# A change to a kernel

A Trainium2 kernel in raw Bass. Each change is traced through the code before it is run; then its result is given, and at the end why.

## The inputs

From the reference program:

~~~python
D_MODEL = 1024
BATCH = 1
SEQ = 512
DEPTH = 4
N_MIXERS = 3
N_MLA_LAYERS = (DEPTH + 2) // 3
N_SWA_LAYERS = (DEPTH + 1) // 3
N_FOX_LAYERS = DEPTH // 3
BLOCK = 128
NEG_INF = -1e30
RMS_EPS = 1e-6
LN_EPS = 1e-5
DEEPNORM_ALPHA = (2 * DEPTH) ** 0.25
DEEPNORM_BETA = (8 * DEPTH) ** -0.25
MLA_HEADS = 16
MLA_NOPE_DIM = 64
MLA_ROPE_DIM = 32
MLA_V_DIM = 64
MLA_Q_RANK = 384
MLA_KV_RANK = 256
ROPE_THETA = 10000.0
MLA_WIDTH = MLA_HEADS * MLA_V_DIM
MLA_IN = MLA_Q_RANK + MLA_KV_RANK + MLA_ROPE_DIM + MLA_WIDTH
SWA_Q_HEADS = 16
SWA_KV_HEADS = 4
SWA_GROUP = SWA_Q_HEADS // SWA_KV_HEADS
SWA_HEAD_DIM = 64
WINDOW = 128
SWA_WIDTH = SWA_Q_HEADS * SWA_HEAD_DIM
SWA_KV_WIDTH = SWA_KV_HEADS * SWA_HEAD_DIM
SWA_IN = 2 * SWA_WIDTH + 2 * SWA_KV_WIDTH
FOX_HEADS = 16
FOX_HEAD_DIM = 64
FOX_WIDTH = FOX_HEADS * FOX_HEAD_DIM
FOX_IN = 4 * FOX_WIDTH + FOX_HEADS
DEPTH_2 = 1
HEAD_DIM = 64
MIX_WIDTH = D_MODEL
GROUP_WIDTH = MIX_WIDTH // 4
CONV_WIDTH = 3
IDX_HEADS = 8
def setup_inputs(seed=0):
    out = dict(first_inputs(seed))
    for name, value in second_inputs(seed + 1).items():
        if name != "x":
            out[name + "_2"] = value
    return out
def setup_inputs(seed=0):
    import zlib
    import numpy as np
    out = dict(_drawn_inputs(seed))
    spreads = {}
    factors = {'mla_q_norm': 8.0, 'mla_kv_norm': 8.0, 'swa_sinks': 7.72, 'g_ple_2': 23.548}
    for name, (base, spread) in spreads.items():
        noise = np.random.default_rng([zlib.crc32(name.encode()), seed]).standard_normal(out[name].shape)
        drawn = base * np.exp(spread * noise) if base else spread * noise
        out[name] = jnp.asarray(drawn.astype(out[name].dtype))
    for name, factor in factors.items():
        out[name] = (out[name] * factor).astype(out[name].dtype)
    return out
~~~

## The kernel

This version passes the check below. Parts that the changes do not touch are left out, as marked.

~~~python
from contextlib import ExitStack
import numpy as np
import concourse.bass as bass
from concourse import mybir
F32 = mybir.dt.float32
F32R = mybir.dt.float32r
I32 = mybir.dt.int32
ALU = mybir.AluOpType
ACT = mybir.ActivationFunctionType
P = 128
S = 512
T = S // P
D = 1024
KD = D // P
# ... lines 15 to 19 left out
BIG = 1e32
HD = 64
HEADS = 16
GROUP = 4
ROPE = 32
# ... lines 25 to 38 left out
RAW = 3
LEAD = 3
UNIT = 1024
CAUSAL_KEYS = [128, 256, 384, 512]
# ... lines 43 to 54 left out
def plan_units(w):
# ... lines 56 to 64 left out
    def mla(j):
# ... lines 66 to 70 left out
            tile("gate", w_in, QR + KVR + ROPE + i * P)
# ... lines 72 to 74 left out
        def rope(g):
# ... lines 76 to 111 left out
    tile("gate", swa, D + 512)
# ... lines 113 to 116 left out
        tile("gate", swa, D + 512 + i * P)
# ... lines 118 to 131 left out
        tile("gate", fox, 3 * D + HEADS + (i + 1) * P)
# ... lines 133 to 170 left out
def build(nc, w, consts, out):
    units = plan_units(w)
    ctx = ExitStack()
    with ctx:
        def sb(name, shape, dt=F32):
# ... lines 176 to 179 left out
        OTh, OTl = sb("OTh", [P, KD, S], F32R), sb("OTl", [P, KD, S], F32R)
# ... lines 181 to 190 left out
        ident, ident_r = sb("ident", [P, P]), sb("ident_r", [P, P], F32R)
# ... lines 192 to 212 left out
        banks = ctx.enter_context(nc.psum_tensor("banks", [P, 8, S], F32))
        bank = [banks[:, i, :] for i in range(8)]
# ... lines 215 to 266 left out
        ident_round, sel_done = sem("ident_round"), sem("sel_done")
# ... lines 268 to 273 left out
        ps_done, ps_free = sem("ps_done"), sem("ps_free")
        pnb, pexp, pinv, pnorm = sem("pnb"), sem("pexp"), sem("pinv"), sem("pnorm")
        pt_done, pt_free = sem("pt_done"), sem("pt_free")
# ... lines 277 to 282 left out
        class Count:
            def __init__(self):
                self.u = 0
                self.g = 0
                self.hi = 0
                self.tmp = 0
                self.head = 0
                self.tile = 0
                self.xt = 0
                self.src = 0
                self.own = 0
                self.cp = self.sq = self.vec = self.idx = self.aug = self.sg = 0
                self.pair = self.sch = self.tch = self.spill = self.back = self.inv = 0
                self.early = False
                self.dev = 0
                self.ln = 0
# ... lines 299 to 302 left out
        for u, unit in enumerate(units):
            slot_at[u % RAW] += 16 * len(unit[3])
            raw_at.append(slot_at[u % RAW])
            n_fix += 2 * unit[4]
            fix_at.append(n_fix)
# ... lines 308 to 314 left out
        class Head:
            def __init__(self, q, k, rows, vb, v, keys, scale, bias, dst, gate=None, sink=None, sel=False, packed=0):
                self.q, self.k, self.rows, self.vb, self.v, self.keys, self.scale = q, k, rows, VV[vb], v, keys, scale
                self.bias, self.dst, self.gate, self.sink, self.sel, self.p0 = bias, dst, gate, sink, sel, packed
                self.window = keys is WINDOW_KEYS
                self.at = [sum(keys[:t]) for t in range(T)]
                self.pn = [256, 256, 256, 128] if self.window else [512, 384, 256, 128]
                self.pt = [0, self.pn[0], self.pn[0] + self.pn[1] + 128, self.pn[0] + self.pn[1]]
            def score(self, b, t):
                return SB[b][:, self.at[t]:self.at[t] + self.keys[t]]
            def tiles(self, j):
                return range(j, min(j + 2, T) if self.window else T)
        class Pair:
            def __init__(self, q, k, vb, va, keys, scale, bias, dst, gate=None, sinks=None, rope=None, aug=None, sel=False):
                self.rope, self.aug, self.sel = rope, aug, sel
                self.q, self.k, self.vb, self.va, self.keys, self.scale = q, k, VV[vb], va, keys, scale
                self.bias, self.dst, self.gate, self.sinks = bias, dst, gate, sinks
# ... lines 332 to 344 stand in the diff
                ts = next(ts for ts in self.s_chunks if t in ts)
                return sum(self.keys[u] for u in ts[:ts.index(t)])
            def tiles(self, j):
                return range(j, min(j + 2, T) if self.window else T)
            def t_width(self, js):
                return sum(self.pn[j] for j in js)
        def causal(h):
            return lambda t: zmask[:, S - CAUSAL_KEYS[t]:S]
        def mla_pairs():
            return [Pair(3 + i % 2, i % 3, i // 2 % 2, [(i % 2 * 2 + x) * HD for x in range(2)], CAUSAL_KEYS, MLA_SCALE,
                         lambda t, x: zmask[:, S - CAUSAL_KEYS[t]:S], (OTh, OTl, MLA_OUT[i]), gate=i,
                         rope=(QKl if i % 2 else QKh)[:, 5 + i // 2 % 2, :]) for i in range(HEADS // 2)]
        def swa_pairs():
            return [Pair(4 + i % 4, i // 2, 0, [i // 2 * HD] * 2, WINDOW_KEYS, SCALE,
                         lambda t, x: misc[:, 256 + 256 * x + (128 if t == 0 else 0):512 + 256 * x],
                         (OTh, OTl, i), gate=i, sinks=(2 * i, 2 * i + 1)) for i in range(HEADS // 2)]
        def aug_q(g):
            return (QKl if g % 2 else QKh)[:, 6, :]
        def aug_k(g, odd):
            if odd:
                return (OTl if g % 2 else OTh)[:, 5, :]
            return (QKl if g % 2 else QKh)[:, 7, :]
        def fox_pairs():
            return [Pair(i % 3, 3 + i % 3, i // 2 % 2, [(i % 2 * 2 + x) * HD for x in range(2)], CAUSAL_KEYS, SCALE,
                         lambda t, x: zmask[:, S - CAUSAL_KEYS[t]:S], (OTh, OTl, i), gate=i,
                         aug=(aug_q(i // 2), aug_k(i // 2, i % 2), i // 2)) for i in range(HEADS // 2)]
        def rel_pairs():
            return [Pair(p, 4 + p, 1 - p // 2, [(p % 2 * 2 + x) * HD for x in range(2)], CAUSAL_KEYS, SCALE,
                         lambda t, x, p=p: G[:, (2 * p + x + 4) % 8, S - CAUSAL_KEYS[t]:S],
                         (OTh, OTl, (6, 7, 4, 5)[p]), sel=p >= 2) for p in range(4)]
        SEL = [None, misc[:, 0:256], misc[:, 256:640], misc[:, 640:1152]]
        WORK = SEL
        SEL_R = [None, OTl[:, 4, 0:256], OTh[:, 4, 0:384], OTh[:, 5, :]]
        RELU = [PB[:, S * i:S * i + S] for i in range(4)]
        IW = PB[HD:HD + IDX_HEADS, 0:S]
        CONV_A, CONV_H, CONV_Y = PB[:, 2048:2560], PB[:, 2574:3088], PB[:, 3104:3616]
        POOL_B = [PB[:, 2048:2576], PB[:, 2576:3104], PB[:, 3104:3632]]
        POOL_W = [PB[:, 3840 + P * c:3840 + P * (c + 1)] for c in range(2)]
        FZ, FA, FE = (AB[:, 5120 + T * HEADS * i:5120 + T * HEADS * (i + 1)] for i in range(3))
        FT = AB[:, 5312:5312 + T * HEADS].rearrange("p (t h) -> p t h", t=T)
        TRI = PB[:, 3584:4096]
# ... lines 386 to 393 left out
        ff_dst = [(QKh, QKl, m) if m < 8 else (OTh, OTl, m - 8) for m in range(KF_A)]
        ff_dst += [(QKh, QKl, m) for m in range(KF - KF_A)]
        GAINS = [(qg[:, :, 0:3], w["mla_q_norm"]), (qg[:, :, 3:5], w["mla_kv_norm"])]
        CONSTANTS = [(sink[:, :], w["swa_sinks"][0].partition_broadcast(P)),
# ... lines 398 to 401 left out
        def _(pe):
# ... lines 403 to 416 left out
            def begin(n=0):
                g = c.g + n
                if g in place:
                    return bank[place[g]]
                if g >= 2:
                    pe.wait_ge(bank_free[g % 2], g // 2)
                return bank[PROJ + g % 2]
# ... lines 424 to 426 left out
            def released():
                gone.append((grp, c.g))
            woven = []
            def weave():
                if woven:
                    woven[-1]()
            opened = []
            def columns(part, lo, hi, first, last, low_at=0):
# ... lines 435 to 437 left out
                for n, (wt, xt) in enumerate(((h, XTh), (h, XTl), (l, XTh))):
                    if n == 2 and low_at:
                        pe.wait_ge(lo_done, low_at)
                    for k in range(nk):
                        mm = nc.tensor.matmul(o, wt[:, k, :], xt[:, k, lo:hi], start=first and n == 0 and k == 0,
                                              stop=last and n == 2 and k == nk - 1, skip_group_check=True)
                        if last and (n * nk + k) % 3 == 2 and n * nk + k < 3 * nk - 1:
                            weave()
                return mm
            def tile(name, n0=0):
                if opened:
                    part, done = opened.pop(0)
# ... lines 450 to 498 left out
            def value_half(parts, half):
                o = begin()
                for t in (2 * half, 2 * half + 1):
                    ts = slice(t * P, (t + 1) * P)
                    for n, (xt, low) in enumerate(((XTh, 0), (XTl, 0), (XTh, 1))):
                        if n == 2 and t == 0:
                            pe.wait_ge(lo_done, c.u)
                        for k in range(KD):
                            mm = nc.tensor.matmul(o[:, 256 * (t % 2):256 * (t % 2) + 256], xt[:, k, ts], parts[k // 4][low][:, k % 4, :],
# ... lines 508 to 516 left out
            def attention(heads, between=None):
                a0 = c.head
                def scores(i):
                    hd, a = heads[i], a0 + i
                    r = slice(0, hd.rows)
                    if a in ready:
                        groups_stored(pe, ready[a])
                    if hd.rows == HD + 2 and i % 2 == 0 and i != 2:
                        pe.wait_ge(aug_in[i % 4 // 2], 16 * (4 * (i // GROUP) + (0 if i % 4 else 8)))
                    for t in (0, 2, 1, 3):
                        if t != 2 and a:
                            pe.wait_ge(s_free, 3 * (a - 1) + S_BANK[t] + 1)
                        ts = slice(t * P, (t + 1) * P)
                        ks = slice((t + 1) * P - hd.keys[t], (t + 1) * P)
                        mm = three(bank[S_BANK[t]][:, S_COL[t]:S_COL[t] + hd.keys[t]],
                                   QKh[r, hd.q, ts], QKl[r, hd.q, ts], QKh[r, hd.k, ks], QKl[r, hd.k, ks], True, True)
                        if t:
                            mm.then_inc(s_done, 1)
                def turn(i):
                    hd, a = heads[i], a0 + i
                    pe.wait_ge(p_done, a + 1)
                    for j in (0, 1, 3, 2):
                        if j != 3 and a:
                            pe.wait_ge(t_free, 3 * (a - 1) + j + 1)
                        for t in hd.tiles(j):
                            col = hd.at[t] + j * P - ((t + 1) * P - hd.keys[t])
                            o = (hd.pn[1] if j == 3 else 0) + (t - j) * P
                            mm = nc.tensor.transpose(bank[PT_BANK[j]][:, o:o + P], SB[a % 2][:, col:col + P], ident[:, :])
                        if j != 1:
                            mm.then_inc(t_done, 1)
                def mix(i):
# ... lines 548 to 552 left out
                    for j in range(T):
                        mm = nc.tensor.matmul(o[0:HD, j * P:j * P + hd.pn[j]], hd.vb[:, j, hd.v:hd.v + HD],
# ... lines 555 to 557 left out
                scores(0)
                for i in range(len(heads)):
                    if i + 1 < len(heads):
                        scores(i + 1)
                    if between:
                        between(i)
                    turn(i)
                    if i:
                        mix(i - 1)
                mix(len(heads) - 1)
                c.head += len(heads)
# ... lines 569 to 574 stand in the diff
                    pr = pairs[i]
                    if ch == 0 and a0 + i in ready_q:
                        groups_stored(pe, ready_q[a0 + i])
                    if ch == 0 and a0 + i in ready_rope:
# ... lines 579 to 586 stand in the diff
                    for t in pr.s_chunks[ch]:
                        ts, ks, cols = at(t)
# ... lines 589 to 595 stand in the diff
                    if pr.sel:
                        pe.wait_ge(ident_round, 1)
                        pe.wait_ge(sel_done, max(pr.s_chunks[ch]))
                    for t in pr.s_chunks[ch]:
                        ts, ks, cols = at(t)
                        if pr.aug:
# ... lines 602 to 618 stand in the diff
                def turn(i, x, ch):
                    if i < 0 or ch >= len(pairs[i].t_chunks):
                        return
                    pr, a = pairs[i], a0 + i
# ... lines 623 to 628 stand in the diff
                            col = pr.at[t] + j * P - ((t + 1) * P - pr.keys[t])
                            mm = nc.tensor.transpose(bank[4 + c.tch % 2][:, o:o + P], SBP[a % 2][x][:, col:col + P], ident[:, :])
                            o += P
                    mm.then_inc(pt_done, 1)
                    c.tch += 1
                def mix(i):
                    if i < 0:
                        return
                    pr, a = pairs[i], a0 + i
# ... lines 638 to 640 left out
                    pe.wait_ge(pt_free, t_first[i] + 2 * len(pr.t_chunks))
                    for j in range(T):
                        for x in range(2):
                            mm = nc.tensor.matmul(o[HD * x:HD * x + HD, j * P:j * P + pr.pn[j]],
                                                  pr.vb[:, j, pr.va[x]:pr.va[x] + HD],
# ... lines 646 to 649 left out
                def step(i, n):
                    if n == 0:
                        turn(i, 0, 0)
                    elif n == 1:
                        turn(i, 0, 1)
                    elif n == 2:
                        scores(i + 2, 0)
                    elif n == 3:
                        turn(i, 0, 2)
                    elif n == 4:
                        turn(i, 1, 0)
                    elif n == 5:
                        scores(i + 2, 1)
                    elif n == 6:
                        turn(i, 1, 1)
                    elif n == 7:
                        turn(i, 1, 2)
# ... lines 667 to 672 stand in the diff
                        def next_step():
                            if len(todo) >= points[0]:
                                step(i, todo.pop(0))
                            points[0] -= 1
                        ahead(0)
                        step(i, todo.pop(0))
                        step(i, todo.pop(0))
                        woven.append(next_step)
                        ahead(1)
                        ahead(2)
                        woven.pop()
                    for n in todo:
# ... lines 685 to 691 stand in the diff
            def half_step(k, t, half, src, part, first, last):
                ah, al = src(k, slice(t * P, (t + 1) * P))
                hs = slice(half * S, (half + 1) * S)
                return three(bank[2 * t + half][:, :], ah, al, part[0][:, 0, hs], part[1][:, 0, hs], first, last)
            def row_step(k, t, src, part, first, last):
                for half in range(2):
                    mm = half_step(k, t, half, src, part, first, last)
                return mm
# ... lines 700 to 704 left out
            def out_ahead(name, src, k, chunk_at=None):
                pe.wait_ge(ps_free, c.sch)
# ... lines 707 to 710 left out
                begun.append(unit(name))
                for t in range(2):
                    for half in range(2):
                        half_step(k, t, half, src, begun[k], k == 0, False)
                        if half if k == 1 else t == 0:
                            weave()
            def out_rows(name, n, src, first=True, last=True, turned=None, turn_at=None, chunk_at=None, early=None):
# ... lines 718 to 721 left out
                for k in range(n - held):
# ... lines 723 to 728 left out
                    for t in range(T):
                        if ahead and t < 2:
                            continue
                        if paired and k == 0 and t == 2:
                            pe.wait_ge(pt_free, c.tch)
# ... lines 734 to 736 left out
                    gone.append(mid(mm))
# ... lines 738 to 746 left out
                def turn(n_row):
                    turn_tile(ROWS[n_row], turned)
                for n_row, t in enumerate(ROWS):
                    for i in range(held):
                        if n_row == 0:
                            parts.append(unit(name))
                        mm = row_step(n - held + i, t, src, parts[i], False, i == held - 1)
                        if n_row == T - 1 and i < held - 1:
                            gone.append(mid(mm))
# ... lines 756 to 758 left out
                        if (n_row, i) in turn_at:
                            turn(turn_at[n_row, i])
                gone.append((y_done, c.tile))
                pe.wait_ge(xt_lo, at0 + 4)
                early(turn)
                pe.wait_ge(xt_lo, c.xt)
            def turn_tile(t, src, ready=None):
# ... lines 766 to 770 left out
                for half in range(2):
                    for i in range(4):
                        ch = 4 * half + i
                        mm = nc.tensor.transpose(bank[2 * t + half][:, i * P:(i + 1) * P],
                                                 src(t)[:, ch * P:(ch + 1) * P], ident[:, :])
                    mm.then_inc(xt_done, 1)
                    c.xt += 1
            def of(*tiles):
                return lambda k, ts: (tiles[0][:, k, ts], tiles[1][:, k, ts])
            def mla(j):
# ... lines 781 to 792 left out
                tile("gate")
                tile("gate")
                def query(p):
                    h, l = unit("q_up")
                    o = begin()
                    for k in range(3):
                        mm = three(o[:, :], h[:, k, :], l[:, k, :], OTh[:, k, :], OTl[:, k, :], k == 0, k == 2)
                        if k < 2:
                            weave()
                    end(mm)
                    released()
                    ready_q[c.pair + p] = c.g
                    weave()
                def rope(g):
                    h, l = unit("q_rope")
# ... lines 808 to 814 stand in the diff
                kv = []
                def keys(g):
                    kv.append(unit("kv_up"))
                    h, l = kv[-1]
                    for x in range(2):
                        o = begin()
                        for k in range(2):
                            mm = three(o[:, :], h[:, k, x * P:(x + 1) * P], l[:, k, x * P:(x + 1) * P],
                                       OTh[:, 3 + k, :], OTl[:, 3 + k, :], k == 0, k == 1)
                        end(mm)
                    ready_q[c.pair + 2 * g] = c.g
                def vals(g):
                    h, l = kv[-1]
                    for half in range(2):
                        o = begin()
                        for t in (2 * half, 2 * half + 1):
                            ts = slice(t * P, (t + 1) * P)
                            for k in range(2):
                                mm = three(o[:, 256 * (t % 2):256 * (t % 2) + 256], OTh[:, 3 + k, ts], OTl[:, 3 + k, ts],
# ... lines 834 to 837 left out
                def fill(i, pos):
                    if i == -2:
                        if pos == 0:
                            pe.wait_ge(c_lo, 5 * j + 3)
                            rope(0)
                            query(0)
                            pe.wait_ge(c_lo, 5 * j + 5)
                            keys(0)
# ... lines 846 to 848 left out
                        elif pos == 1:
                            rope(1)
                    elif i % 2 and i < 5:
                        g = (i + 3) // 2
                        if pos == 1:
                            if i > 0:
                                rope(g)
                            query(i + 3)
                            if i < 0:
                                tile("gate")
                        elif pos == 2:
                            keys(g)
# ... lines 861 to 863 left out
                        tile("gate")
                    elif pos == 2 and i < 6 and i % 2 == 0:
                        query(i + 3)
                def src(k, ts):
                    return OTh[:, MLA_OUT[k], ts], OTl[:, MLA_OUT[k], ts]
# ... lines 869 to 876 left out
            for _ in range(16):
                nc.tensor.transpose(bank[0][:, 0:P], ident[:, :], ident[:, :])
# ... lines 879 to 909 left out
                    tile("gate")
            pair_attention(swa_pairs(), fill, lambda k: out_ahead("out", of(OTh, OTl), k))
            vf = []
            def value_part(o, t, n):
                ts = slice(t * P, (t + 1) * P)
# ... lines 915 to 963 left out
                    tile("gate")
# ... lines 965 to 979 left out
            def idx_block(n):
                t, h0 = 1 + n // 2, n % 2 * 4
                keys = CAUSAL_KEYS[t]
# ... lines 983 to 1087 left out
            def project(t):
# ... lines 1089 to 1097 left out
                ts = slice(t * P, (t + 1) * P)
# ... lines 1099 to 1118 left out
        def _(sp):
# ... lines 1120 to 1129 left out
            for u in range(NU):
# ... lines 1131 to 1135 left out
                for k, c0, n, src in units[u][3]:
                    dst = view(w_raw, u, RAW)
                    if k is None:
                        dst = dst[:, :, c0:c0 + n]
                    else:
                        dst = dst[:, k, c0:c0 + n]
                        if len(src.shape) == 3:
                            dst = dst.rearrange("p (h c) -> p h c", c=HD)
                    sp.dma_start(dst, src).then_inc(raw_in[u % RAW], 16)
# ... lines 1145 to 1157 left out
        def _(act):
# ... lines 1159 to 1187 left out
            def hi(dst, src, scale=1.0):
                nc.scalar.activation(dst, src, ACT.Copy, scale=scale).then_inc(g_hi, 1)
# ... lines 1190 to 1210 left out
            def gate(i):
                o = group()
                nc.scalar.activation(G[:, i, :], o[:, :], ACT.Tanh, scale=0.5).then_inc(g_hi, 1)
# ... lines 1214 to 1218 left out
            def attention(heads, between=None):
# ... lines 1220 to 1240 left out
                def store(i):
                    hd = heads[i]
                    h, l, ch, r0 = hd.dst
# ... lines 1244 to 1261 left out
            def pair_attention(pairs, fill, exps_first=()):
                a0, n_pairs = c.pair, len(pairs)
                def exps(i, x):
# ... lines 1265 to 1273 left out
                    if pr.sinks is not None:
                        ins = nc.scalar.activation(es[:, b, n0:n0 + 4], nb[:, b, n0:n0 + 4], ACT.Exp,
                                                   bias=sink[:, pr.sinks[x]:pr.sinks[x] + 1])
# ... lines 1277 to 1287 left out
                def turned(i):
# ... lines 1289 to 1291 left out
                    for x in range(2):
                        for js in pr.t_chunks:
                            act.wait_ge(pt_done, c.tch + 1)
                            width = pr.t_width(js)
                            nc.scalar.activation(PTP[x][:, pr.pt[js[0]]:pr.pt[js[0]] + width],
                                                 bank[4 + c.tch % 2][:, 0:width], ACT.Copy).then_inc(pt_free, 1)
                            c.tch += 1
                def store(i):
# ... lines 1300 to 1302 left out
                    h, l, ch = pr.dst
                    if pr.gate is None:
                        src = group()[:, :]
                        fill(i, 3)
                        nc.scalar.activation(h[:, ch, :], src, ACT.Copy).then_inc(po_hi, 1)
# ... lines 1308 to 1311 left out
                def gated_high(i):
                    if i not in at_group:
                        return
                    h, l, ch = pairs[i].dst
                    g = at_group[i]
                    act.wait_ge(bank_free[(g - 1) % 2], (g + 1) // 2)
                    nc.scalar.activation(h[:, ch, :], otmp[:, :], ACT.Copy).then_inc(po_hi, 1)
# ... lines 1319 to 1350 left out
            def turned_tile(t, save=False):
                ts = slice(t * P, (t + 1) * P)
# ... lines 1353 to 1445 left out
            def rope_tables(j, n):
                rows = slice(ROPE * n, ROPE * n + ROPE)
                act.dma_start(COS[rows, :], consts["rope"][0:ROPE, :]).then_inc(rope_in[j], 16)
                act.dma_start(SIN[rows, :], consts["rope"][ROPE:2 * ROPE, :]).then_inc(rope_in[j], 16)
            def mla(j):
# ... lines 1451 to 1469 left out
                def high_latents(lo, hi):
                    for i in range(lo, hi):
                        act.wait_ge(c_tmp, 5 * j + i + 1)
                        nc.scalar.activation(OTh[:, i, :], G[:, 2 + i, :], ACT.Copy).then_inc(c_hi, 1)
# ... lines 1474 to 1481 left out
                def rope(g):
# ... lines 1483 to 1487 left out
                def keys(g, x):
# ... lines 1489 to 1544 left out
            nc.scalar.activation(ident_r[:, :], ident[:, :], ACT.Copy).then_inc(ident_round, 1)
# ... lines 1546 to 1549 left out
            act.dma_start(misc[:, 0:256], consts["window"]).then_inc(win_in, 16)
# ... lines 1551 to 1595 left out
            nc.scalar.activation(FE, FA, ACT.Exp, scale=-1.0).then_inc(own, 1)
            act.wait_ge(own, c.own + 2)
            nc.scalar.activation(FA, FE, ACT.Ln, bias=1.0).then_inc(own, 1)
# ... lines 1599 to 1668 left out
            def idx_block(n):
                keys = CAUSAL_KEYS[1 + n // 2]
                for h in range(4):
# ... lines 1672 to 1676 left out
                    nc.scalar.activation(RELU[h][:, 0:keys], bank[h][:, 0:keys], ACT.Relu).then_inc(idx_r, 1)
# ... lines 1678 to 1738 left out
            for lo, hi_m in ((0, KF_A), (KF_A, KF)):
                for m in range(lo, hi_m):
# ... lines 1741 to 1744 left out
                    h, l, ch = ff_dst[m]
                    from_tmp(h[:, ch, :])
                if lo == 0:
                    advance(hi_m)
                    act.wait_ge(w_mid, mark["y3"])
                    nc.scalar.activation(Y3[:, 0:S], bank[6][:, :], ACT.Copy).then_inc(y3, 1)
# ... lines 1751 to 1761 left out
        def _(dve):
# ... lines 1763 to 1808 left out
            def attention(heads, between=None):
                a0 = c.head
                def maxima(i):
                    hd, a = heads[i], a0 + i
                    b = a % 2
                    if a >= 2:
                        dve.wait_ge(t_done, 3 * (a - 1))
                    if hd.window:
                        slope = 2.0 ** (-8.0 * (hd.sink + 1) / HEADS)
                        link(nc.vector.tensor_scalar(misc[:, 256 + 256 * (i % 2):512 + 256 * (i % 2)], misc[:, 0:256],
                                                     -slope / hd.scale, None, ALU.mult))
                    for t in (0, 2, 1, 3):
                        dve.wait_ge(s_done, 3 * a + S_BANK[t] + 1)
                        o = bank[S_BANK[t]][:, S_COL[t]:S_COL[t] + hd.keys[t]]
                        if hd.sel and t:
                            link(nc.vector.tensor_tensor(hd.score(b, t), o, hd.bias(t), ALU.add))
                            ins = nc.vector.tensor_tensor_reduce(hd.score(b, t), hd.score(b, t), SEL[t], 1.0, -3e38,
                                                                 ALU.add, ALU.max, mx[:, b, t:t + 1])
                        else:
                            ins = nc.vector.tensor_tensor_reduce(hd.score(b, t), o, hd.bias(t), 1.0, -3e38,
                                                                 ALU.add, ALU.max, mx[:, b, t:t + 1])
                        if t:
                            ins.then_inc(s_free, 1)
                    dve.wait_ge(s_free, 3 * a + 3)
                    if hd.sink is None:
                        ins = nc.vector.tensor_scalar(nb[:, b, 0:4], mx[:, b, 0:4], -hd.scale, None, ALU.mult)
                    else:
                        ins = nc.vector.tensor_scalar(nb[:, b, 0:4], mx[:, b, 0:4], -hd.scale, nsink[:, hd.sink:hd.sink + 1],
                                                      ALU.mult, ALU.min)
                    ins.then_inc(nb_done, 1)
# ... lines 1839 to 1849 left out
                def gated(i):
                    hd = heads[i]
                    o = outs[i] = (group(), c.g)
                    rows = slice(hd.dst[3], hd.dst[3] + HD)
# ... lines 1854 to 1858 left out
                def rest(i):
                    hd = heads[i]
                    h, l, ch, r0 = hd.dst
# ... lines 1862 to 1864 left out
                    lo(l[rows, ch, :], src, h[rows, ch, :]).then_inc(bank_free[(g - 1) % 2], 1)
                maxima(0)
                for i in range(len(heads)):
                    norm(i)
                    if i >= 2:
                        rest(i - 2)
                    if between:
                        between(i)
                    if i + 1 < len(heads):
                        maxima(i + 1)
                    if i:
                        gated(i - 1)
                rest(len(heads) - 2)
                gated(len(heads) - 1)
                rest(len(heads) - 1)
                c.head += len(heads)
            gate_at = {}
# ... lines 1882 to 1887 stand in the diff
                    pr, a = pairs[i], a0 + i
                    b = a % 2
                    if ch == 0 and pr.window:
                        for x in range(2):
                            slope = 2.0 ** (-8.0 * (pr.sinks[x] + 1) / HEADS)
                            ins = nc.vector.tensor_scalar(misc[:, 256 + 256 * x:512 + 256 * x], misc[:, 0:256],
                                                          -slope / pr.scale, None, ALU.mult)
                        link(ins)
                    dve.wait_ge(ps_done, c.sch + 1)
                    for x in range(2):
# ... lines 1898 to 1904 stand in the diff
                    c.sch += 1
                    if ch < len(pr.s_chunks) - 1:
                        return
                    dve.wait_ge(ps_free, c.sch)
                    for x in range(2):
                        ns = slice(4 * x, 4 * x + 4)
                        if pr.sinks is None:
                            ins = nc.vector.tensor_scalar(nb[:, b, ns], mx[:, b, ns], -pr.scale, None, ALU.mult)
                        else:
                            ins = nc.vector.tensor_scalar(nb[:, b, ns], mx[:, b, ns], -pr.scale,
                                                          nsink[:, pr.sinks[x]:pr.sinks[x] + 1], ALU.mult, ALU.min)
                        ins.then_inc(pnb, 1)
                def norm(i, x):
                    if not 0 <= i < n_pairs:
                        return
                    pr, a = pairs[i], a0 + i
                    b, ns = a % 2, slice(4 * x, 4 * x + 4)
                    dve.wait_ge(pexp, 2 * a + x + 1)
                    if pr.sinks is not None:
# ... lines 1924 to 1932 left out
                def mixed(i):
                    if i < 0:
                        return
                    pr, a = pairs[i], a0 + i
                    h, l, ch = pr.dst
# ... lines 1938 to 1946 left out
                    if pr.gate is None:
                        low_part(i, src).then_inc(bank_free[(c.g - 1) % 2], 1)
                def low_part(i, src):
                    h, l, ch = pairs[i].dst
                    dve.wait_ge(po_hi, a0 + i + 1)
                    return nc.vector.tensor_tensor(l[:, ch, :], src, h[:, ch, :].bitcast(F32), ALU.subtract)
                def gated_low(i):
                    if i >= 0 and pairs[i].gate is not None:
# ... lines 1955 to 1962 stand in the diff
                    if i in norm_first:
                        norm(i + 1, 1)
                    fill(i, 1)
# ... lines 1966 to 1972 stand in the diff
                    if i in norm_last:
                        norm(i + 1, 1)
                    fill(i, 6)
                gated_low(n_pairs - 1)
                c.tch += 2 * len(pairs[0].t_chunks) * n_pairs
                c.pair += n_pairs
            def low(t):
                ts = slice(t * P, (t + 1) * P)
                for half in range(2):
                    dve.wait_ge(xt_hi, c.xt + 1)
                    c.xt += 1
                    ks = slice(4 * half, 4 * half + 4)
                    nc.vector.tensor_tensor(XTl[:, ks, ts], bank[2 * t + half][:, :].rearrange("p (k n) -> p k n", k=4),
                                            XTh[:, ks, ts].bitcast(F32), ALU.subtract).then_inc(xt_lo, 1)
# ... lines 1987 to 2067 left out
            def mla(j):
# ... lines 2069 to 2075 left out
                def low_latent(i):
                    dve.wait_ge(c_hi, 5 * j + i + 1)
                    nc.vector.tensor_tensor(OTl[:, i, :], G[:, 2 + i, :], OTh[:, i, :].bitcast(F32), ALU.subtract).then_inc(c_lo, 1)
# ... lines 2079 to 2110 left out
                def rope(g):
# ... lines 2112 to 2129 left out
                def keys(g, x):
# ... lines 2131 to 2291 left out
            def top(n):
                for _ in range(min(n, len(rounds))):
# ... lines 2294 to 2296 left out
                    if t not in rounds:
                        nc.vector.tensor_scalar(SEL_R[t], WORK[t], TAKEN / 2, NEG, ALU.is_gt, ALU.mult).then_inc(sel_done, 1)
# ... lines 2299 to 2363 left out
            for lo_m, hi_m in ((0, KF_A), (KF_A, KF)):
                for m in range(lo_m, hi_m):
# ... lines 2366 to 2368 left out
                    h, l, ch = ff_dst[m]
                    nc.vector.tensor_tensor(otmp[:, :], o[:, :], SG[m % 2], ALU.mult).then_inc(g_tmp, 1)
                    stored(lo(l[:, ch, :], otmp[:, :], h[:, ch, :]))
                if lo_m == 0:
                    dve.wait_ge(w_mid, mark["y3"])
                    nc.vector.tensor_copy(Y3[:, S:2 * S], bank[7][:, :]).then_inc(y3, 1)
# ... lines 2375 to 2398 left out
        def _(pool):
# ... lines 2400 to 2404 left out
            def fix(u):
                if u < NU and units[u][4]:
# ... lines 2407 to 2410 left out
                    dst = v[:, :, ncol // 2:ncol].rearrange("p k (h c) -> p k h c", c=ROPE)
                    pool.tensor_copy(dst[:, :, :, 0:16], src[:, :, :, 16:32]).then_inc(fixed, 1)
                    pool.tensor_copy(dst[:, :, :, 16:32], src[:, :, :, 0:16]).then_inc(fixed, 1)
# ... lines 2414 to 2447 left out
            def conv_low(cc):
                pool.wait_ge(g_hi, mark["conv_hi", cc])
                pool.tensor_tensor(OTl[:, cc, :], otmp[:, :], OTh[:, cc, :].bitcast(F32), ALU.subtract).then_inc(conv_lo, 1)
            pool.wait_ge(pool_cst, 2)
            pool.wait_ge(lo_done, 1)
            for u in range(1, NU):
# ... lines 2454 to 2464 left out
                if u < 3:
                    dst, src = GAINS[u - 1]
                    pool.dma_start(dst, src).then_inc(qg_in, 16)
                elif u < 3 + len(CONSTANTS):
                    dst, src = CONSTANTS[u - 3]
                    pool.dma_start(dst, src).then_inc(cst, 16)
# ... lines 2471 to 2483 left out
def tables():
# ... lines 2485 to 2493 left out
    rope = np.concatenate([cos, cos, -sin, sin])
    dist = q + P - np.arange(2 * P)[None, :]
    window = np.where((dist >= 0) & (dist < P), dist, BIG).astype(f)
# ... lines 2497 to 2508 left out
def kernel(**inputs):
    cols = {n: np.asarray(inputs[n]) for n in ("mla_q_norm", "mla_kv_norm", "fox_b_f", "pool_scale_2", "rel_bias_2", "conv_w_2")}
# ... lines 2511 to 2530 left out
~~~

## The check

Each version is built for the chip and then run in the instruction-level simulator with its race detector on. The run must end, and the outputs must be finite and agree with the reference within bounds. A version can fail by a data race, a semaphore race, a deadlock, NaN or inf, wrong values, a read of memory that it has not written, or a refusal by the build. The simulator fills memory that was never written with NaN and refuses most reads of bytes that still belong to an earlier tile.

## Change 1, to the kernel above

~~~diff
--- before.py
+++ after.py
@@ -332,13 +332,16 @@
                 self.window = keys is WINDOW_KEYS
                 self.at = [sum(keys[:t]) for t in range(T)]
                 self.pn = [256, 256, 256, 128] if self.window else [512, 384, 256, 128]
-                self.s_chunks = [(0, 1), (2, 3)] if self.window else [(2, 0), (1,), (3,)] if sel else [(2, 0), (3,), (1,)]
+                self.s_chunks = [(0, 1), (2, 3)] if self.window else [(2, 0), (1,), (3,)] if sel else [(1,), (2, 0), (3,)]
+                self.s_banks = None if sel else [0, 2] if self.window else [4, 0, 2]
                 self.t_chunks = [(0, 1), (2, 3)] if self.window else [(0,), (1, 3), (2,)]
                 self.pt, n = {}, 0
                 for js in self.t_chunks:
                     for j in js:
                         self.pt[j] = n
                         n += self.pn[j]
+            def s_bank(self, n, ch, x):
+                return bank[(2 * (n % 2) if self.sel else self.s_banks[ch]) + x]
             def score(self, b, x, t):
                 return SBP[b][x][:, self.at[t]:self.at[t] + self.keys[t]]
             def s_col(self, t):
@@ -569,6 +572,9 @@
             def pair_attention(pairs, fill, ahead):
                 a0, n_pairs = c.pair, len(pairs)
                 t_first = [c.tch + 2 * len(pairs[0].t_chunks) * i for i in range(n_pairs)]
+                s_first, s_len = c.sch, len(pairs[0].s_chunks)
+                at_end = not pairs[0].sel
+                shared = at_end and not pairs[0].window
                 def scores(i, ch):
                     if not 0 <= i < n_pairs or ch >= len(pairs[i].s_chunks):
                         return
@@ -579,8 +585,14 @@
                         pe.wait_ge(rope_done, ready_rope[a0 + i])
                     if ch == 0 and pr.aug and i % 2 == 0:
                         pe.wait_ge(aug_in[pr.aug[2]], 16 * 6)
-                    if c.sch >= 2:
+                    if not at_end:
                         pe.wait_ge(ps_free, c.sch - 1)
+                    elif i == 0:
+                        pe.wait_ge(ps_free, s_first)
+                    else:
+                        pe.wait_ge(ps_free, c.sch - s_len + 1)
+                    if shared and ch == 0 and c.tch:
+                        pe.wait_ge(pt_free, c.tch)
                     def at(t):
                         return (slice(t * P, (t + 1) * P), slice((t + 1) * P - pr.keys[t], (t + 1) * P),
                                 slice(pr.s_col(t), pr.s_col(t) + pr.keys[t]))
@@ -589,7 +601,7 @@
                         for n, (qp, kp) in enumerate(((QKh, QKh), (QKh, QKl), (QKl, QKh))):
                             for x in range(2):
                                 r = slice(HD * x, HD * x + HD)
-                                mm = nc.tensor.matmul(bank[2 * (c.sch % 2) + x][:, cols], qp[r, pr.q, ts], kp[r, pr.k, ks],
+                                mm = nc.tensor.matmul(pr.s_bank(c.sch, ch, x)[:, cols], qp[r, pr.q, ts], kp[r, pr.k, ks],
                                                       start=n == 0 and t == pr.s_chunks[ch][0],
                                                       stop=n == 2 and pr.rope is None and not pr.aug and not (pr.sel and t),
                                                       skip_group_check=True)
@@ -602,17 +614,17 @@
                             aq, ak, _ = pr.aug
                             for x in range(2):
                                 r = slice(HD * x, HD * x + HD)
-                                mm = nc.tensor.matmul(bank[2 * (c.sch % 2) + x][:, cols], aq[r, ts], ak[r, ks],
+                                mm = nc.tensor.matmul(pr.s_bank(c.sch, ch, x)[:, cols], aq[r, ts], ak[r, ks],
                                                       start=False, stop=True, skip_group_check=True)
                         if pr.sel and t:
                             for x in range(2):
-                                mm = nc.tensor.matmul(bank[2 * (c.sch % 2) + x][:, cols], ident_r[:, :], SEL_R[t],
+                                mm = nc.tensor.matmul(pr.s_bank(c.sch, ch, x)[:, cols], ident_r[:, :], SEL_R[t],
                                                       start=False, stop=True, skip_group_check=True)
                         if pr.rope is not None:
                             for n, kp in enumerate((QKh, QKl)):
                                 for x in range(2):
                                     r = slice(HD * x, HD * x + HD)
-                                    mm = nc.tensor.matmul(bank[2 * (c.sch % 2) + x][:, cols], pr.rope[r, ts], kp[r, 7, ks],
+                                    mm = nc.tensor.matmul(pr.s_bank(c.sch, ch, x)[:, cols], pr.rope[r, ts], kp[r, 7, ks],
                                                           start=False, stop=n == 1, skip_group_check=True)
                     mm.then_inc(ps_done, 1)
                     c.sch += 1
@@ -623,6 +635,8 @@
                     pe.wait_ge(pnorm, 2 * a + x + 1)
                     if c.tch >= 2:
                         pe.wait_ge(pt_free, c.tch - 1)
+                    if shared and x == 0 and ch < 2 and i + 1 < n_pairs:
+                        pe.wait_ge(ps_free, s_first + s_len * (i + 1) + 1)
                     o = 0
                     for j in pr.t_chunks[ch]:
                         for t in pr.tiles(j):
@@ -667,6 +681,18 @@
                 for i in range(-2, n_pairs):
                     fill(i, 0)
                     todo = [0, 1, 2, 5, 3, 4, 6, 7]
+                    if at_end and i == -2:
+                        for ch in range(s_len):
+                            scores(0, ch)
+                    if at_end and i < n_pairs - 1:
+                        todo = []
+                        rest = [(x, ch) for x in range(2) for ch in range(len(pairs[0].t_chunks))]
+                        def next_turn():
+                            if rest:
+                                turn(i, *rest.pop(0))
+                        next_turn()
+                        next_turn()
+                        woven.append(next_turn)
                     if i == n_pairs - 1:
                         todo = [n for n, ch in ((0, 0), (1, 1), (3, 2), (4, 0), (6, 1), (7, 2)) if ch < len(pairs[i].t_chunks)]
                         points = [4]
@@ -685,7 +711,15 @@
                         step(i, n)
                     fill(i, 1)
                     fill(i, 2)
-                    scores(i + 2, 2)
+                    if at_end and i < n_pairs - 1:
+                        woven.pop()
+                        while rest:
+                            next_turn()
+                        if i > -2:
+                            for ch in range(s_len):
+                                scores(i + 2, ch)
+                    elif not at_end:
+                        scores(i + 2, 2)
                     mix(i)
                     fill(i, 3)
                 c.pair += n_pairs
@@ -808,7 +842,10 @@
                     o = begin()
                     for k in range(3):
                         mm = three(o[:, :], h[:, k, :], l[:, k, :], OTh[:, k, :], OTl[:, k, :], k == 0, k == 2)
+                        if k < 2:
+                            weave()
                     end(mm)
+                    weave()
                     released()
                     for p in range(2):
                         ready_rope[c.pair + 2 * g + p] = 8 * j + 2 * g + p + 1
@@ -1882,6 +1919,7 @@
             def pair_attention(pairs, fill, norm_last=(), norm_first=()):
                 a0, n_pairs = c.pair, len(pairs)
                 t_first = [c.tch + 2 * len(pairs[0].t_chunks) * i for i in range(n_pairs)]
+                s_len, at_end = len(pairs[0].s_chunks), not pairs[0].sel
                 def maxima(i, ch):
                     if not 0 <= i < n_pairs or ch >= len(pairs[i].s_chunks):
                         return
@@ -1898,7 +1936,7 @@
                         if ch == 0 and i >= 2:
                             dve.wait_ge(pt_done, t_first[i - 2] + (x + 1) * len(pr.t_chunks))
                         for t in pr.s_chunks[ch]:
-                            o = bank[2 * (c.sch % 2) + x][:, pr.s_col(t):pr.s_col(t) + pr.keys[t]]
+                            o = pr.s_bank(c.sch, ch, x)[:, pr.s_col(t):pr.s_col(t) + pr.keys[t]]
                             ins = nc.vector.tensor_tensor_reduce(pr.score(b, x, t), o, pr.bias(t, x), 1.0, -3e38,
                                                                  ALU.add, ALU.max, mx[:, b, 4 * x + t:4 * x + t + 1])
                     ins.then_inc(ps_free, 1)
@@ -1955,8 +1993,15 @@
                         low_part(i, otmp[:, :]).then_inc(po_lo, 1)
                 for i in range(-2, n_pairs):
                     fill(i, 0)
-                    maxima(i + 2, 0)
-                    maxima(i + 2, 1)
+                    if not at_end:
+                        maxima(i + 2, 0)
+                        maxima(i + 2, 1)
+                    elif i == -2:
+                        for ch in range(s_len):
+                            maxima(0, ch)
+                    elif i >= 0:
+                        for ch in range(1, s_len):
+                            maxima(i + 1, ch)
                     gated_low(i - 1)
                     fill(i, 4)
                     norm(i + 1, 0)
@@ -1966,7 +2011,10 @@
                     if i not in norm_last and i not in norm_first:
                         norm(i + 1, 1)
                     fill(i, 2)
-                    maxima(i + 2, 2)
+                    if not at_end:
+                        maxima(i + 2, 2)
+                    elif i > -2:
+                        maxima(i + 2, 0)
                     if i < 0:
                         fill(i, 3)
                     mixed(i)
~~~

### Trace

1. Hunks in order.
- `Pair`: for causal pairs without `sel`, `s_chunks` becomes `[(1,), (2, 0), (3,)]`. `s_banks` is `[4, 0, 2]` for causal, `[0, 2]` for window, `None` for `sel`; `s_bank` returns a bank.
- PE `pair_attention`: `s_first`, `s_len`, `at_end`, `shared`.
- PE `scores`: new waits on `ps_free` and `pt_free`; four matmul outputs through `s_bank`.
- PE `turn`: a wait on `ps_free` for banks 4 and 5.
- PE loop: `scores(0, *)` at i = -2, turns woven into fills, `scores(i + 2, *)` after fill 2.
- MLA `rope(g)` on PE: `weave()` after k = 0, k = 1 and `end`.
- DVE: `maxima` reads through `s_bank`; its calls are moved.

2. Bank contents. Causal widths are 128, 256, 384, 512. Chunk (1,) has 256 columns in banks 4/5; (2,0) has 384 + 128 = 512 in banks 0/1, if `s_col(0)` gives 384; (3,) has 512 in banks 2/3. Does `s_col` still work? It finds `ts` by membership in `s_chunks`, so t = 0 gives `keys[2]` = 384. `start` is set at n = 0 for the first t of the chunk. The Trainium skill (PSUM page) says this clears written-bits for the whole bank in the written quadrants, so t = 0 overwrites its untouched columns at n = 0 and then adds. Chunk (1,) starts its own bank, over whatever a transpose left. Closed.

3. Reuse of a score bank. Causal, `s_first` = F. Pair 0 waits `ps_free >= F`, all earlier scores read. Pair 1 chunk 0 has `c.sch` = F+3 and waits F+1, `maxima(0, 0)`, the last reader of 4/5; chunk 1 waits F+2, chunk 2 waits F+3. Pair 7 chunk 0: `c.sch` = F+21, wait F+19, the increment of `maxima(6, 0)`. Exact each time. For window, `c.sch - 2 + 1` is `c.sch - 1`, and chunks use banks 0/1 and 2/3. The increment sits on the last DVE instruction of x = 1, after the x = 0 reads on one in-order queue. Closed.

4. Banks 4/5 shared with transposes. Can scores overwrite a transpose that ACT has not read? Before chunk 0: `if shared and ch == 0 and c.tch: pe.wait_ge(pt_free, c.tch)`. At `scores(2, 0)`, all six `turn(0, ...)` have been issued, since `while rest: next_turn()` runs first, so the wait covers all six. Can a transpose overwrite unread scores? `turn(0, 0, 0)` waits `ps_free >= F + 3*1 + 1` = F+4, the increment of `maxima(1, 0)`. Both banks are covered because that increment follows the x = 1 read. For i = 6 it is F+22, `maxima(7, 0)`. For i = 7 no scores follow `turn(6)`, which already waited F+22; between turns `pt_free >= c.tch - 1` protects the parity bank. Closed by the two waits.

5. Other occupants of banks 4/5 on entry. `turn_tile` with t = 2 writes them; `out_rows` ends with `pe.wait_ge(xt_lo, c.xt)`, which follows DVE's read of each bank. Groups may be put elsewhere by `place`, whose contents are left out. Pair 0 also waits `groups_stored` where `ready_q` names it, and MLA waits `c_lo` to 5j+3 and 5j+5 first. No printed line shows a placed group unread there. Not decidable further.

6. DVE order, where i is not in `norm_last`. i = -2: `maxima(0, 0..2)`. i = -1: norms of pair 0, then `maxima(1, 0)`. i = 0: `maxima(1, 1)`, `maxima(1, 2)`, norms of pair 1, `maxima(2, 0)`. PE order of `ps_done` is pair 0, pair 1, pair 2 in chunk order, matching `c.sch + 1`. At i = 6, `maxima(7, 1..2)` run and `maxima(8, 0)` returns; at i = 7 both return. Every chunk is read once.

7. `SBP` and `mx` reuse. `maxima(2, 0)` writes buffer 0 after `pt_done` reaches `t_first[0]` + 3 for x = 0 and + 6 for x = 1. Chunks 1 and 2 follow on the same queue. `mx[:, b]` of pair 0 was read by its `nb` instruction at i = -2, and `nb[:, b]` is rewritten only after `norm` waited on `pexp`. For window pairs, `misc[:, 256...]` is rewritten by `maxima(i+1, 0)` only after `maxima(i, 1)`, which is called at the start of the same loop trip, or for i = 0 in trip -2. Closed.

8. Does PE hang at `turn(0)`? It needs `pnorm` of pair 0 and `maxima(1, 0)`, both in DVE trip -1. The latter needs `scores(1, 0)`, issued at the end of PE trip -1, which needs F+1. DVE `maxima(2, 0)` sits after `fill(0, 2)`, as does PE `scores(2, 0)`; before the change both sides also had chunk 2 there. No cycle in the printed lines.

9. Does weaving hang on ACT? `turned(i)` reads all six turns in one run. Before, PE issued all six before `fill(i, 1)`, so ACT had to serve them ahead of that fill's groups. Now only two precede it. Take MLA i = 1: two turns, then `rope(2)` with three weaves gives five, then `query(4)` weaves the sixth. The first group that needs the rope group's bank back is in `keys(2)`, two groups later, with all six issued. `tile("gate")` has nk = 8 and last 24 matmuls, with weaves at 2, 5, ..., 20, seven among these, more than the four left. The begin of `rope(2)` depends on groups from trip 0; whether ACT reads them before `turned(1)` is in lines left out. A woven turn writes 4/5 while the open group is in a projection bank, and `mm` still names the last group matmul at `end(mm)`.

10. ACT `exps`. Pair i+1's `nb` is now finished at the start of DVE trip i rather than in trip i-1, and `norm(i+1, 0)` needs `exps(i+1, 0)` later in trip i. If ACT asked for it before something that `mixed(i-1)` awaits, a cycle would form; lines 1319 to 1350 are left out, so this remains open. Is `pnorm` for turns affected? No, norms keep their trip.

11. Operands written later than before? `scores(i+2)` moves later, so could a refill of q, k or rope hit an unread slot? MLA query(i+3) uses slot 3+(i+3)%2, last read by pair i+1, whose scores end PE trip i-1. Keys at i = 1 fill slots 1 and 2 (pairs 4, 5), last read by pairs 1 and 2, issued by trip 0. Keys at i = 3 fill slots 0 and 1, last read by pairs 3 and 4, issued by trip 2. Rope at i = 3 replaces pairs 2 and 3, issued by trip 1. Fox pair 5 writes `OTh[:, 5, :]` only after `mix(5)`, and `scores(7)`, the last `aug_k` reader, precede that mix. None needs scores of its own trip.

12. Last pair and `sel`. At i = 7 `todo` holds turns only, and `out_ahead` uses banks 0 to 3 after `ps_free >= c.sch`; `out_rows` reaches t = 2 after `pt_free >= c.tch`. With `sel`, `at_end` is false, the old steps, old banks `2 * (n % 2)` and wait `c.sch - 1` remain; `s_banks` of `None` is never indexed.

13. Weighing. No fault was found. The riskiest access is the causal chunk (1,) written into banks 4/5 between transposes, closed by `pe.wait_ge(pt_free, c.tch)` one way and `s_first + s_len * (i + 1) + 1` the other. The remaining doubt is a hang through the unseen ACT order or a placed group in bank 4/5. The forecast is a pass.

Verdict before the run: it passes the check (chance of passing: 77 in 100).

### Result

The version failed with a data race.

~~~text
PsumBankConflict: PSUM bank conflict (core 0): DVE READ(banks) and the earlier PE WRITE(banks) both use PSUM bank 0, partitions 0-31, and nothing orders them: the earlier instruction is PE instruction #6624 and engine DVE is only synchronized with PE instructions through #6567.
Prior Instruction I-7989 :  PE Matmult wait:S[sel_done]>=2 out=[dt.float32@banks_set:[[4096, 128], [1, 384]]] in=[dt.float32r@OTh_set+2048:[[4096, 128], [1, 384]], dt.float32r@ident_r_set:[[128, 128], [1, 128]]] start_tensor_calc=False stop_tensor_calc=True tile_size=(128, 128) tile_position=(0, 0) 
Current Instruction I-16502 : DVE TENSOR_TENSOR_REDUCE_ADD_MAX wait:S[ps_done]>=93 out=[dt.float32@AB_set+5504:[[8192, 128], [1, 384]], dt.float32@mx_set+10:[[16, 128], [1, 1]]] in=[dt.float32@banks_set:[[4096, 128], [1, 384]], dt.float32@G_set+3200:[[4096, 128], [1, 384]], -300000000000000000000000000000000000000, 1] isa_opcode=174 verify=True op_name=TENSOR_TENSOR_REDUCE_ADD_MAX rd1_en=True subdim=0 shape=CustomDveShape.TTSS imm2=0.0 row=1 perf_max=0 stateful=False 
~~~

## Trying a fix

The DVE read, `ps_done>=93` into `mx_set+10`, is `maxima(1, 1)` of `rel_pairs`, t = 2, x = 0. The earlier PE write, `sel_done>=2`, is `scores(2, 0)`. Earlier calls use 24 + 16 + 24 + 24 = 88 chunks, so the write has `c.sch` 94, parity bank 0, and waits `ps_free >= 92`; the reader of bank 0 raises it to 93. `rel_pairs` sets `sel=p >= 2`, so `at_end = not pairs[0].sel` is True for a call whose pairs mix two bank schemes. A repair must give the whole call one scheme. A shorter wait alone would still move its selection work to the new order. All four rel pairs, and only they, lack a gate, so `s_banks` can mark the call on PE and DVE alike.

~~~diff
--- before.py
+++ after.py
@@ -333,6 +333,6 @@
                 self.at = [sum(keys[:t]) for t in range(T)]
                 self.pn = [256, 256, 256, 128] if self.window else [512, 384, 256, 128]
-                self.s_chunks = [(0, 1), (2, 3)] if self.window else [(2, 0), (1,), (3,)] if sel else [(1,), (2, 0), (3,)]
-                self.s_banks = None if sel else [0, 2] if self.window else [4, 0, 2]
+                self.s_banks = None if gate is None else [0, 2] if self.window else [4, 0, 2]
+                self.s_chunks = [(0, 1), (2, 3)] if self.window else [(1,), (2, 0), (3,)] if self.s_banks else [(2, 0), (1,), (3,)] if sel else [(2, 0), (3,), (1,)]
                 self.t_chunks = [(0, 1), (2, 3)] if self.window else [(0,), (1, 3), (2,)]
                 self.pt, n = {}, 0
@@ -342,5 +342,5 @@
                         n += self.pn[j]
             def s_bank(self, n, ch, x):
-                return bank[(2 * (n % 2) if self.sel else self.s_banks[ch]) + x]
+                return bank[(2 * (n % 2) if self.s_banks is None else self.s_banks[ch]) + x]
             def score(self, b, x, t):
                 return SBP[b][x][:, self.at[t]:self.at[t] + self.keys[t]]
@@ -574,5 +574,5 @@
                 t_first = [c.tch + 2 * len(pairs[0].t_chunks) * i for i in range(n_pairs)]
                 s_first, s_len = c.sch, len(pairs[0].s_chunks)
-                at_end = not pairs[0].sel
+                at_end = pairs[0].s_banks is not None
                 shared = at_end and not pairs[0].window
                 def scores(i, ch):
@@ -1920,5 +1920,5 @@
                 a0, n_pairs = c.pair, len(pairs)
                 t_first = [c.tch + 2 * len(pairs[0].t_chunks) * i for i in range(n_pairs)]
-                s_len, at_end = len(pairs[0].s_chunks), not pairs[0].sel
+                s_len, at_end = len(pairs[0].s_chunks), pairs[0].s_banks is not None
                 def maxima(i, ch):
                     if not 0 <= i < n_pairs or ch >= len(pairs[i].s_chunks):
~~~

The rel call regains its earlier chunk order, parity banks, wait of `c.sch - 1` and DVE order, so chunk 94 waits for 93, the read of bank 0. The MLA, window and Fox calls keep the changed schedule, and the run had already come past them. Chunk totals stay equal, so the parity at entry is the old one. What remains is a fault after the rel scores that the first message hid, which looks unlikely. Chance of passing: 93 in 100.

The patched version passed the check.

The pass confirms that the relative call is sound with one bank rotation for its four pairs; the patched version was not run on a chip. It cures the fault and gives up the late scores and woven turns in that call, while the gated calls keep them. No hunk was tested alone. "A repair must give the whole call one scheme" is too strict: with the banks left mixed, a wait of `c.sch - 1` for pairs 2 and 3 would also order each reuse of banks 0 to 3 (not run). In "A shorter wait alone", the wait would be stricter: `c.sch - 1` is a higher count than `c.sch - s_len + 1`.

## Why change 1 failed

The rule comes from the message: two accesses by different engines to one bank, in the same 32 partitions, must be ordered. A wait on `ps_free` gives that order only if its distance does not exceed the distance at which the bank is reused. Before the change every list rotated through two bank pairs, and `ps_free >= c.sch - 1` matched that reuse exactly, whatever `sel` was.

A chip could be harmed (not run): scores can be lost, and the Trainium skill's PSUM page says a TensorE write meeting a VectorE read in one bank and quadrant raises PSUM_COLLISION.

The trace in hindsight. Step 12 went wrong: "With `sel`, `at_end` is false, the old steps, old banks `2 * (n % 2)` and wait `c.sch - 1` remain". It took `sel` as a property of the list, where the printed `sel=p >= 2` varies it inside one list.

Step 3 checked `c.sch - s_len + 1` only for uniform causal and window lists, where a causal bank is reused after three chunks. For pairs 2 and 3 the rotation repeats after two, so every wait there is one short: chunk 95, in bank 2, waits 93 and needs 94; chunk 96 waits 94 and needs 95; chunk 97 waits 95 and needs 96. The patched version closes these too. Step 6 also ran only eight-pair lists, though its finding that every chunk is read once, in PE order, holds for the relative call. Running the four relative pairs by hand would have shown the race.

To carry over. When a schedule is chosen from `pairs[0]` but banks and chunks are chosen per pair, run every list whose constructor varies that flag. For each chunk, compare the wait's distance with the distance at which its bank is reused.
